# A change to a kernel

A Trainium2 kernel in raw Bass. Each change is traced through the code before it is run; then its result is given, and at the end why.

## The inputs

From the reference program:

~~~python
D_MODEL = 1024
BATCH = 1
SEQ = 128
DEPTH = 1
DEC_BATCH = 1
DEC_SEQ = 256
PAST_LEN = 128
GRID_W = 64
EPS = 1e-6
N_MOD = 6
A_HEADS = 8
A_HEAD_DIM = 64
A_V_DIM = 2 * A_HEAD_DIM
A_QK_W = A_HEADS * 2 * A_HEAD_DIM
A_V_W = A_HEADS * A_V_DIM
Q_BLOCK = 128
ROPE_BASE = 10000.0
S_INNER = 2 * D_MODEL
S_HEADDIM = 64
S_HEADS = S_INNER // S_HEADDIM
S_GROUPS = 4
S_HPG = S_HEADS // S_GROUPS
S_STATE = 128
S_CONV = 3
S_CHUNK = 128
S_CONV_CH = S_INNER + 2 * S_GROUPS * S_STATE
N_EXPERTS = 16
EC_FACTOR = 2
D_FF = 2 * D_MODEL
IN_SIZES = (A_QK_W, A_QK_W, A_V_W, S_INNER, S_CONV_CH, 2 * S_HEADS, 2 * D_MODEL)
IN_SPLIT = tuple(sum(IN_SIZES[:i + 1]) for i in range(len(IN_SIZES) - 1))
IN_WIDTH = sum(IN_SIZES)
kernel_name = 'hybrid_diffattn_ssd_ec_diffusion_step'
~~~

The reference program's inputs, by name, type and shape:

~~~text
x_prompt: float32 [1, 128, 1024]
x_sample: float32 [1, 256, 1024]
cache_k: float32 [1, 1, 128, 8, 128]
cache_v: float32 [1, 1, 128, 8, 128]
state_ssd: float32 [1, 1, 2, 32, 64, 128]
c: float32 [1, 1024]
c_ctx: float32 [1024]
w_ada: float32 [1, 1024, 6144]
b_ada: float32 [1, 6144]
g_pre_mix: float32 [1, 1024]
g_post_mix: float32 [1, 1024]
g_pre_ffn: float32 [1, 1024]
g_post_ffn: float32 [1, 1024]
w_in: float32 [1, 1024, 10304]
lam_q1: float32 [1, 64]
lam_k1: float32 [1, 64]
lam_q2: float32 [1, 64]
lam_k2: float32 [1, 64]
w_subln: float32 [1, 128]
conv_w: float32 [1, 3, 3072]
conv_b: float32 [1, 3072]
dt_bias: float32 [1, 2, 32]
a_log: float32 [1, 2, 32]
d_skip: float32 [1, 32]
w_ssd_norm: float32 [1, 2048]
w_o_attn: float32 [1, 1024, 1024]
w_o_ssd: float32 [1, 2048, 1024]
w_out: float32 [1, 1024, 1024]
w_router: float32 [1, 1024, 16]
w_gate: float32 [1, 16, 1024, 2048]
w_up: float32 [1, 16, 1024, 2048]
w_down: float32 [1, 16, 2048, 1024]
~~~

## The kernel

This version passes the check below. Parts that the changes do not touch are left out, as marked.

~~~python
import math
from contextlib import ExitStack
import numpy as np
import concourse.bass as bass
from concourse import mybir
F32 = mybir.dt.float32
U32 = mybir.dt.uint32
ALU = mybir.AluOpType
ACT = mybir.ActivationFunctionType
AX = mybir.AxisListType
P = 128
NT = 3
NTOK = NT * P
D = 1024
KT = D // P
EPS = 1e-6
CW = 512
A_HEADS, A_HD, A_VD = 8, 64, 128
S_INNER, S_HEADS, S_HD, S_GROUPS, S_STATE = 2048, 32, 64, 4, 128
S_HPG = S_HEADS // S_GROUPS
NE, CAP_P, CAP_S, D_FF = 16, 16, 32, 2048
CAP = CAP_P + CAP_S
HALF = P // 2
GE = 4
# ... lines 25 to 30 left out
FF_SLOTS = 6
C_ID, C_ON, C_TF, C_TB, C_COS, C_SIN, C_IO, C_END = 0, 128, 256, 384, 512, 768, 1024, 1026
HEAD_ORDER = np.arange(P).reshape(2, 2, 2, A_HD // 4).transpose(0, 2, 1, 3).reshape(P)
ADA_ORDER = (0, 2, 1, 3, 4, 5, 6, 7, 8, 9, 10, 11)
V_A, V_B, V_DT, V_AL, V_DS, V_END = 0, 96, 209, 273, 337, 369
def mixer_chunks():
    todo = [(("ada", n), "w_ada", ADA_ORDER[n] * CW, 0, slot) for n, slot in enumerate((0, 1, "a", "b"))]
    ring = [(("x", 4), "w_in", B0, 0), (("x", 5), "w_in", C0, 0)]
    for g in range(S_GROUPS):
# ... lines 40 to 55 stand in the diff
def by_partition(block):
    return block.reshape(KT, P, -1).transpose(1, 0, 2).reshape(P, -1)
def lay_out_small(inputs):
    def col(name):
        return np.asarray(inputs[name], np.float32).reshape(-1, P).T
    def row(name):
# ... lines 62 to 73 left out
def lay_out_weights(inputs):
# ... lines 75 to 80 left out
    gate, up, down = (np.asarray(inputs[n])[0] for n in ("w_gate", "w_up", "w_down"))
# ... lines 82 to 123 left out
        self.eng, self.sem, self.n = eng, sem, 0
# ... lines 125 to 129 left out
def build(nc, t_in, t_out, consts, scratch):
    ctx = ExitStack()
    with ctx:
        arena = ctx.enter_context(nc.sbuf_tensor("arena", [P, 53184], F32))
        psum = ctx.enter_context(nc.psum_tensor("psum", [P, 8, 512], F32))
        sems = {}
        def sem(name):
            if name not in sems:
                sems[name] = ctx.enter_context(nc.semaphore(name))
            return sems[name]
        def at(kib, *shape):
            n = int(np.prod(shape))
            off = int(kib * 256)
            assert off + n <= 53184, (kib, shape)
            v = arena[:, off:off + n]
            if len(shape) == 1:
                return v
            names = "abcd"[:len(shape)]
            return v.rearrange(f"p ({' '.join(names)}) -> p {' '.join(names)}",
                               **{k: s for k, s in zip(names[1:], shape[1:])})
        slots = [at(16 * s, KT, CW) for s in range(FF_SLOTS)]
        slot_pairs = [at(32 * s, 2, KT * CW) for s in range(FF_SLOTS // 2)]
        cst = at(96, C_END)
        ident, tri_f, tri_b = cst[:, C_ID:C_ID + P], cst[:, C_TF:C_TF + P], cst[:, C_TB:C_TB + P]
        ones = cst[:, C_ON:C_ON + P]
# ... lines 155 to 163 left out
        vec_a, vec_b = vecs[:, V_A:V_B], vecs[:, V_B:V_DT]
        dt_bias, a_neg, d_skip = vecs[:, V_DT:V_AL], vecs[:, V_AL:V_DS], vecs[:, V_DS:V_END]
        cond = at(109, KT, 32)
        mod = small(48, 2)
# ... lines 168 to 171 left out
        free_after_ssd = sm[0]
# ... lines 173 to 178 left out
        h1T = at(110, KT, NTOK)
        mergedT = at(122, KT, NTOK)
# ... lines 181 to 205 left out
        gsT = at(192.25, KT, NTOK)
# ... lines 207 to 210 left out
        gaT = at(190, KT, NTOK)
# ... lines 212 to 214 left out
        prob = at(71, 2, 2, NTOK)
        amix = at(77, 2, NTOK)
# ... lines 217 to 223 stand in the diff
        wr, wr_scaled = at(free_after_ssd, KT, NE), at(free_after_ssd + 0.5, 2, KT, NE)
        wr_shift, wr_bias = at(free_after_ssd + 1.5, 2, KT, NE), at(free_after_ssd + 2.5, 2, NE)
        l_bias = at(free_after_ssd + 2.625, 2, NE)
        lg, affin = at(free_after_ssd + 2.75, NT, NE), at(free_after_ssd + 3, NT, NE)
# ... lines 228 to 231 left out
        early_6, early_7a, early_7b = at(178, KT, CW), at(194, 6, CW), at(130, 2, CW)
# ... lines 233 to 242 left out
        sq_out = at(166, D)
        ysq_out = at(162, 2, CW)
# ... lines 245 to 251 stand in the diff
        diag = at(203.75, 2, 4, P)
# ... lines 253 to 259 stand in the diff
        chunk_no = {c[0]: n for n, c in enumerate(MIXER_CHUNKS)}
        chunk_slot = [c[4] for c in MIXER_CHUNKS]
        slot_load = [chunk_slot[:n].count(s_) for n, s_ in enumerate(chunk_slot)]
        last_in_slot = [max([m for m in range(n) if chunk_slot[m] == s_], default=None) for n, s_ in enumerate(chunk_slot)]
        AT = {}
        units = [(g, t) for g in range(S_GROUPS) for t in range(NT)]
        def beside(g, t):
            if g + 1 < S_GROUPS:
                return [[("x", g + 1, 0), ("x", g + 1, 1)], [("x", g + 1, 2), ("x", g + 1, 3), ("z", g + 1, 0)],
                        [("z", g + 1, 1), ("z", g + 1, 2)]][t]
# ... lines 270 to 283 stand in the diff
        beside_experts = {(n // 6, n % 6): p for n, p in enumerate(pieces, 4)}
        n_dispatch = len(beside_experts)
# ... lines 286 to 291 left out
        def place(n):
            if n == 15:
                return "ff_early6", 2, early_6
            s_, count = ((n - 9) % FF_SLOTS, 2) if n < 15 else ((n - 16) % FF_SLOTS, 3)
# ... lines 296 to 306 left out
        def _(pe):
            n_p, n_x, n_f, n_t = [0], [0], [0], [0]
            x_ring = [4, 4, 0]
            AT["chunk_end"] = {}
            def p_written():
                pe.wait_ge(sem("p_free"), n_p[0])
            def x_written():
                pe.wait_ge(sem("x_free"), n_x[0])
            def p_bank(k=1):
                n = n_p[0]
                n_p[0] += k
                if n + k > 4:
                    pe.wait_ge(sem("p_free"), n + k - 4)
                return psum[:, n % 4] if k == 1 else None
            def p_done(mm):
                mm.then_inc(sem("p_ready"), 1)
            def x_bank():
                n = n_x[0]
                n_x[0] += 1
                first, size, since = x_ring
                if n - since >= size:
                    pe.wait_ge(sem("x_free"), n - size + 1)
                return psum[:, first + (n - since) % size]
            def x_ring_is(first, size):
                x_written()
                x_ring[:] = first, size, n_x[0]
            def x_done(mm):
                mm.then_inc(sem("x_ready"), 1)
            def chunk(*key):
                n = chunk_no[key]
                slot = chunk_slot[n]
                pe.wait_ge(sem(f"w_in_slot{slot}"), 16 * (slot_load[n] + 1))
                return weight_slot[slot]
            def chunk_used(key, signal="p_ready", value=None):
                AT["chunk_end"][chunk_no[key]] = (signal, n_p[0] if value is None else value)
            def cm_tile(key, ct, src=None, by_block=False):
                src = h1T if src is None else src
# ... lines 344 to 364 left out
            def ada(n, b):
                w = chunk("ada", n)
                for k in range(KT):
                    q = k % 4
                    mm = pe.matmul(b[32 * q:32 * q + 32, :], cond[:, k, :], w[:, k, :], start=k < 4, stop=k >= 4,
                                   tile_position=(0, 32 * q))
                return mm
            def ada_cm(j):
# ... lines 373 to 382 stand in the diff
                ada_at.append(("p_free", n_p[0]))
            ada_at = []
            AT["ada_x"] = []
# ... lines 386 to 416 left out
            for ts in ((0,), (1, 2)):
                b = p_bank()
                for i, t in enumerate(ts):
                    for k in range(KT):
                        mm = pe.matmul(b[:, i * 64:(i + 1) * 64], h1T[:, k, t * P:(t + 1) * P], dt_w[:, k, :],
                                       start=k == 0, stop=k == KT - 1)
                p_done(mm)
# ... lines 424 to 429 stand in the diff
            for t in range(NT):
                transposes([BC[:, g, TOK[t]:TOK[t] + P] for g in range(4)])
            btm_at = n_x[0]
# ... lines 433 to 487 left out
                        pe.wait_ge(sem("x_free"), btm_at)
# ... lines 489 to 514 left out
                        pe.wait_ge(sem("x_free"), hT1_at)
# ... lines 516 to 524 left out
            pe.wait_ge(sem("x_free"), cm_at[5])
            for j in range(2):
                n0 = n_p[0]
                p_bank(4)
                for k2 in range(2):
# ... lines 530 to 532 left out
                    key = ("o_ssd", 2 * j + k2)
                    w = chunk(*key)
                    for ct in range(4):
# ... lines 536 to 539 left out
                        if k2 == 1:
                            p_done(mm)
                    if k2 == 1:
                        chunk_used(key)
# ... lines 544 to 578 stand in the diff
            assert n_p[0] % 2 == 0
            AT["attn"] = n_p[0]
            pe.wait_ge(sem("p_free"), AT["v"])
# ... lines 582 to 585 left out
            def scores(i):
                h, t = pairs[i]
                k0, kn = (0, P) if t == 0 else (P, NTOK)
# ... lines 589 to 608 left out
            for i in range(NA + 2):
                if i + 1 < NA:
                    if pairs[i + 1][1] == 0:
                        pe.wait_ge(sem("f_free"), ropes[2 * pairs[i + 1][0] + 1])
# ... lines 613 to 622 left out
                if i >= NA:
                    ct = i - NA
# ... lines 625 to 627 left out
                    pe.wait_ge(sem("x_free"), o_at[NA - 4])
                    out_of_attn(ct, range(KT - 1))
                if 1 <= i <= NA:
                    h, t = pairs[i - 1]
                    pe.wait_ge(sem("x_free"), aT_at[i - 1])
# ... lines 633 to 637 left out
                    x_done(mm)
                if 2 <= i <= NA + 1:
# ... lines 640 to 655 stand in the diff
                    if ct >= 2:
                        n = n_p[0]
                        p_bank()
# ... lines 659 to 679 left out
                        pe.wait_ge(sem("x_free"), x2_at[t, k // 4])
# ... lines 681 to 684 left out
            def mixer_out(t, j, between={}):
                w_o = chunk("out", j)
                n = 2 * TILES.index(t) + j
                if n >= 4:
                    pe.wait_ge(sem("yg_ready"), n - 3)
# ... lines 690 to 712 left out
            def sample_part(b, q, k):
                for t in (1, 2):
                    mm = pe.matmul(b[:, q * P:(q + 1) * P], x[:, t, k * P:(k + 1) * P], S0_s[:, t - 1, :],
                                   start=t == 1, stop=t == 2)
# ... lines 717 to 726 stand in the diff
            x_to_cm(0, 0)
# ... lines 728 to 734 stand in the diff
            for q in range(2):
                mm = sample_part(first_bank, q, q)
# ... lines 737 to 749 left out
            for half in range(2):
                b = p_bank() if half else x_bank()
                for q in range(4):
# ... lines 753 to 758 stand in the diff
            pe.wait_ge(sem("pads_zero"), 3)
            def piece(kind, n):
                number = piece_no[kind, n]
# ... lines 762 to 792 left out
            def combine(g, half):
# ... lines 794 to 799 left out
                for n, t in enumerate(TILES):
                    bank = combine_banks(g)[half][n]
# ... lines 802 to 807 left out
            def first_expert():
                x_in = xe0[:, :, 0, :]
# ... lines 810 to 815 left out
                for c in range(EC):
# ... lines 817 to 822 left out
                    elif c < 6:
                        pe.wait_ge(sem(f"ff_slot{c}"), 16)
                        w = slots[c]
                    else:
                        name, count, w = place(c)
# ... lines 828 to 834 stand in the diff
                        j, up = (c - 8) // 2, c % 2
                        bank, src, k0 = 5 + j, hT, KT * up
                    opens, closes = c < 8 or not up, c < 8 or up
# ... lines 838 to 851 left out
                    if c < 8:
                        mm.then_inc(sem("gu_ready" if up else "ff_used"), 1)
                        if up and j:
                            h_to_cm(j - 1)
                    else:
                        mm.then_inc(sem(f"d_ready{j}" if up else "ff_used"), 1)
                    if up:
                        piece_after(0, c // 2)
            def unit(m):
                if m >= FIRST_PAIR:
                    p, count = pair_place(m)
                    pe.wait_ge(sem(f"ff_pair{p}"), 16 * count)
                    return slots[2 * p], slots[2 * p + 1]
                for n in (2 * m, 2 * m + 1):
                    name, count, _ = place(n)
                    pe.wait_ge(sem(name), 16 * count)
# ... lines 868 to 975 left out
        def _(sp):
            sp.dma_start(vecs, t_in["vectors"]).then_inc(sem("vec_in"), 16)
            sp.dma_start(x_cm.rearrange("p k n -> p (k n)"), t_in["x_cm"]).then_inc(sem("x_in"), 16)
# ... lines 979 to 987 stand in the diff
                    sp.wait_ge(sem(name), value)
                sp.dma_start(weight_slot[slot].rearrange("p k n -> p (k n)"), mixer_w[n]).then_inc(sem(f"w_in_slot{slot}"), 16)
                if n == chunk_no["x", 4]:
                    sp.dma_start(lam_in.rearrange("p a d -> p (a d)"), t_in["lam"]).then_inc(sem("lam_in"), 16)
                if n == chunk_no["x", 5]:
                    sp.dma_start(dt_w.rearrange("p k n -> p (k n)"), dt_cols).then_inc(sem("dtw_in"), 16)
                    sp.dma_start(cst[:, C_TF:C_END], consts[:, C_TF:C_END]).then_inc(sem("const_rest"), 16)
# ... lines 995 to 997 left out
            def load_early(c, dst, k0, n=None):
                n_ = dst.shape[1]
                n = c if n is None else n
                sp.dma_start(dst.rearrange("p k n -> p (k n)"), expert_w[n // EC, n % EC // 2, :, n % 2, k0 * CW:(k0 + n_) * CW])\
                  .then_inc(sem(f"ff_early{c}"), 16)
            def chunk_used_up(c):
                if c >= 8 and c % 2:
                    sp.wait_ge(sem(f"d_ready{(c - 8) // 2}"), 1)
                elif c % 2:
                    sp.wait_ge(sem("gu_ready"), c // 2 + 1)
                else:
                    sp.wait_ge(sem("ff_used"), c // 2 + 1)
            def unit_used_up(m):
                e, u = divmod(m, 6)
                if e == NE - 1 and u == 2:
                    sp.wait_ge(sem("down_half"), e)
                elif u < 4:
                    sp.wait_ge(sem("up_ready" if u % 2 else "gate_ready"), 2 * e - 1 + u // 2)
                else:
                    sp.wait_ge(sem("down_ready" if u == 5 else "down_half"), e)
            used("o_attn", 0)
            load(0, 0)
            sp.wait_ge(sem("x_ready"), AT["aT_last"])
            load(4, 4)
# ... lines 1022 to 1037 stand in the diff
            load_early(8, early_8b, 4)
            for n in range(9, 15):
# ... lines 1040 to 1049 left out
            for m in range(FIRST_PAIR, 6 * NE):
                p, _ = pair_place(m)
                unit_used_up(m - 3)
                if m < 6 * NE - 3:
                    sp.dma_start(slot_pairs[p], expert_w[m // 6, m % 6]).then_inc(sem(f"ff_pair{p}"), 16)
# ... lines 1055 to 1058 left out
                else:
                    sp.dma_start(slots[2 * p].rearrange("p k n -> p (k n)"), expert_w[m // 6, m % 6, :, 0])\
                      .then_inc(sem(f"ff_pair{p}"), 16)
                    for h in range(2):
                        sp.dma_start(slots[2 * p + 1][:, 4 * h:4 * h + 4].rearrange("p k n -> p (k n)"),
                                     expert_w[m // 6, m % 6, :, 1, 4 * h * CW:4 * (h + 1) * CW])\
                          .then_inc(sem(f"ff_{'last' if m == 6 * NE - 1 else 'mid'}{h}"), 16)
            for n, t in enumerate(TILES[:2]):
                sp.wait_ge(sem("out_ready"), n + 1)
                sp.dma_start(t_out["xs"][0, (t - 1) * P:t * P, :], x[:, t, :]).then_inc(sem("x_stored"), 16)
            for h in range(2):
                sp.wait_ge(sem("out_ready"), NT + h)
                sp.dma_start(t_out["xp"][0][:, h * CW:(h + 1) * CW], x[:, 0, h * CW:(h + 1) * CW]).then_inc(sem("x_stored"), 16)
            sp.wait_ge(sem("x_stored"), 16 * (NT + 1))
# ... lines 1073 to 1086 left out
            pool.wait_ge(sem("x_free"), AT["csT"])
# ... lines 1088 to 1108 left out
                    pool.wait_ge(sem("x_ready"), AT["y"][u - 2])
# ... lines 1110 to 1144 left out
            pool.wait_ge(sem("x_ready"), AT["routed"])
# ... lines 1146 to 1152 left out
        def _(act):
            n_p, n_t, n_c = [0], [0], [0]
            use_of_conv = []
            def p_take():
                n = n_p[0]
                n_p[0] += 1
                act.wait_ge(sem("p_ready"), n + 1)
                return psum[:, n % 4]
            def p_free(ins):
                return ins.then_inc(sem("p_free"), 1)
# ... lines 1163 to 1169 left out
            act.wait_ge(sem("x_in"), 16)
            act.activation(x_sq.rearrange("p k n -> p (k n)"), x_cm.rearrange("p k n -> p (k n)"), ACT.Square)\
               .then_inc(sem("x_sq_ready"), 1)
            def ada(j):
                b = p_take()
                if j >= 2:
                    act.wait_ge(sem("x_ready"), AT["ada_x"][j - 2])
                p_free(act.activation(mod_rows[:, j % 2, :], b[:, :], ACT.Copy))
# ... lines 1178 to 1190 left out
                act.wait_ge(sem("p_free"), n_p[0])
# ... lines 1192 to 1203 left out
                act.wait_ge(sem("p_free"), n)
# ... lines 1205 to 1243 left out
            def distances(u):
                g, t = units[u]
                for d in range(2):
                    n = 2 * u + d
                    act.wait_ge(sem(f"cs_in{n % 4}"), 16 * (n // 4 + 1))
                    for h in range(S_HPG):
                        e_ = ebuf[:, n % 4, h, :]
                        last = act.activation(e_, e_, ACT.Identity, scale=-1.0,
                                              bias=cs[:, t, 32 * d + 8 * g + h:32 * d + 8 * g + h + 1])
                    last.then_inc(sem("d_ready"), 1)
            def decays(u):
# ... lines 1255 to 1257 left out
                act.activation(e_, e_, ACT.Exp, scale=-1.0).then_inc(sem("e_ready"), 1)
                act.wait_ge(sem("x_free"), AT["cb"][u])
                for h in range(S_HPG):
                    last = act.activation(ebuf[:, 2 * (u % 2) + 1, h, :], cbm[:, u % 2, 0, :], ACT.Copy,
                                          scale=dt[:, t, 8 * g + h:8 * g + h + 1])
                last.then_inc(sem("wf_ready"), 1)
# ... lines 1264 to 1276 left out
            for i in range(KT):
                b = p_take()
                if i >= 2:
# ... lines 1280 to 1286 stand in the diff
                act.wait_ge(sem("f_ready"), n_f[0])
                b = psum[:, 4]
                if kind in ("q", "k"):
                    i = n_rope[0]
                    n_rope[0] += 1
                    if i >= 2:
                        act.wait_ge(sem("rope_done"), i - 1)
                    act.activation((qT if kind == "q" else kT)[:, n, 0:P], b[:, 0:P], ACT.Copy)
                    act.activation(rope_raw[:, i % 2, :], b[:, P:NTOK], ACT.Copy).then_inc(sem("f_free"), 1)
                    act.wait_ge(sem("f_free"), n_f[0])
                    for p0 in range(0, P, 32):
                        p1 = p0 ^ 32
# ... lines 1299 to 1310 stand in the diff
                    b = p_take()
                    vb = 0 if t == 0 else t + 1
                    p_free(act.activation(vT[:, vb, j * CW:(j + 1) * CW], b[:, :], ACT.Copy))
# ... lines 1314 to 1325 left out
            for i in range(NA):
                if i + 1 < NA:
# ... lines 1328 to 1335 stand in the diff
                    act.wait_ge(sem("merged_ready"), KT + i - 1)
                p_free(act.activation(proj_tmp[:, i % 2, :], b[:, 0:NTOK], ACT.Copy, scale=0.5))
            def y_square(t, j):
                if t != TILES[0]:
                    act.wait_ge(sem("p_free"), n_p[0] - 1)
# ... lines 1341 to 1352 left out
            act.wait_ge(sem("x_free"), AT["oTa"])
# ... lines 1354 to 1359 left out
            l_exp(1)
# ... lines 1361 to 1368 stand in the diff
                n_ = GE * cap
                for q in range(4):
                    k = 4 * half + q
                    last = act.activation(xe0[:, k, :, o:o + cap], b[:, q * n_:(q + 1) * n_].rearrange("p (e c) -> p e c", c=cap),
# ... lines 1373 to 1379 left out
            def diagonals(n):
# ... lines 1381 to 1383 left out
                for q in range(4):
                    act.activation(diag[:, n % 2, q, :], ident, ACT.Copy,
                                   scale=gpost[:, KT + 4 * j + q, cnd:cnd + 1]).then_inc(sem("diag2_ready"), 1)
            def staged(e, bank, width, c0, qs=(0, 1)):
                i = e % GE
                for q in qs:
                    for dst, lo in ((stage_s, 0), (stage_p, CAP_S)):
                        cp = act.activation(dst[CAP_S * i:CAP_S * (i + 1), c0 + q * width:c0 + (q + 1) * width],
                                            psum[HALF * q + lo:HALF * q + lo + CAP_S, bank, 0:width], ACT.Copy)
                cp.then_inc(sem("stage_written"), 1)
# ... lines 1394 to 1400 stand in the diff
            act.wait_ge(sem("h_done"), 6)
            for e in range(1, NE):
# ... lines 1403 to 1405 left out
                for u in range(2):
# ... lines 1407 to 1409 left out
                    act.activation(sg_wide, psum[:, hidden_banks(e, u)[0], :], ACT.Silu).then_inc(sem("sg_wide_ready"), 1)
# ... lines 1411 to 1426 left out
        def _(dve):
            c = Count(dve, sem("dve_step"))
            n_x, n_t, n_c = [0], [0], [0]
            x_ring = [4, 4, 0]
            z_at = {}
            def x_take():
                n = n_x[0]
                n_x[0] += 1
                dve.wait_ge(sem("x_ready"), n + 1)
                first, size, since = x_ring
                return psum[:, first + (n - since) % size]
            def x_free(ins):
                return ins.then_inc(sem("x_free"), 1)
# ... lines 1440 to 1442 left out
            def x_settle():
                dve.wait_ge(sem("x_free"), n_x[0])
            def wide(v, n):
                return v.unsqueeze(2).broadcast_to([v.shape[0], v.shape[1], n])
# ... lines 1447 to 1465 left out
            for t in range(NT):
                dve.tensor_scalar(rdiag[:, t, :], ident, stat[:, t:t + 1], None, ALU.mult).then_inc(sem("rdiag_ready"), 1)
# ... lines 1468 to 1471 left out
            def ada_cm(s):
                j = ADA_ORDER[s]
                m4 = mod[:, 4 * j:4 * j + 4, :]
                b = x_take()
                parts = b[:, :].rearrange("p (a q r) -> p a r q", a=4, q=4)[:, :, 0:2, :]
# ... lines 1477 to 1482 stand in the diff
                return dve.tensor_copy(dst[:, KT + lo:KT + lo + n, :], mod[:, sh + lo:sh + lo + n, :])
            for half in range(2):
                ada_cm(2 * half)
# ... lines 1486 to 1499 left out
            dve.wait_ge(sem("x_ready"), n_x[0])
            for col in (0, P + 1, PAD + 1):
                last = dve.memset(raw2[:, :, col:col + 1], 0.0)
            last.then_inc(sem("pads_ready"), 1)
# ... lines 1504 to 1520 left out
            def items(todo):
                prev = None
                for it in [*todo, None]:
                    nxt = None
                    if it and it[0] == "x":
# ... lines 1526 to 1528 left out
                        nxt = (conv_out, i, BC[:, 4 * (it[1] - 4) + it[2], :] if it[1] >= 4 else xs[:, it[2], :])
                    elif it and it[0] == "z":
                        nxt = (z_out, it[1], it[2])
# ... lines 1532 to 1537 stand in the diff
            link(dve.tensor_tensor(dt, dt, bias3, ALU.add))
            link(dve.tensor_scalar(cs, dt, -1.0, None, ALU.mult))
# ... lines 1540 to 1551 left out
            link(dve.scalar_tensor_tensor(dt, dt, 0.0, e_cs, ALU.max, ALU.add))
            dve.wait_ge(sem("a_exp"), 1)
# ... lines 1554 to 1559 stand in the diff
            b = x_take()
            x_free(dve.tensor_copy(cs, b[:, 0:NT * 64].rearrange("p (t h) -> p t h", h=64)))
            b = x_take()
# ... lines 1563 to 1567 left out
            dve.wait_ge(sem("x_ready"), n_x[0])
# ... lines 1569 to 1679 left out
            dve.wait_ge(sem("stored"), 32 * S_GROUPS)
            dve.wait_ge(sem("p_free"), AT["gs"])
# ... lines 1682 to 1690 stand in the diff
                i = n_rope[0]
                n_rope[0] += 1
                dst = qT[:, h, P:NTOK] if kind == "q" else kT[:, h, 2 * P:4 * P]
# ... lines 1694 to 1708 left out
            def mix(j):
                n = keys(j)
                dve.wait_ge(sem("p_free"), AT["scores"][j] + 2)
# ... lines 1712 to 1719 left out
            for i in range(NA + 2):
# ... lines 1721 to 1728 left out
                if 1 <= i <= NA:
# ... lines 1730 to 1735 left out
                    dve.tensor_tensor_reduce(out=o_junk, in0=o_sb[:, j % 4, :], in1=o_sb[:, j % 4, :],
                                             scale=1.0 / A_VD, scalar=EPS, op0=ALU.mult, op1=ALU.add,
                                             accum_out=stat[:, 16 + j % 4:17 + j % 4]).then_inc(sem("oms_ready"), 1)
                if 2 <= i <= NA + 1:
# ... lines 1740 to 1747 stand in the diff
                    pw[0] += 1
                    dve.tensor_scalar(o_sb[:, j % 4, :], o_sb[:, j % 4, :], stat[:, 12 + j % 4:13 + j % 4], None, ALU.mult)\
# ... lines 1750 to 1766 left out
            def merge(i):
                dve.wait_ge(sem("p_free"), AT["attn_end"] + i + 1)
                tv = proj_tmp[:, i % 2, :]
                link(dve.scalar_tensor_tensor(tv, gaT[:, i, :], 1.0, tv, ALU.add, ALU.mult))
                dve.tensor_tensor(mergedT[:, i, :], mergedT[:, i, :], tv, ALU.add).then_inc(sem("merged_ready"), 1)
# ... lines 1772 to 1791 left out
                dve.wait_ge(sem("p_free"), at_)
                cols_ = slice(j * CW, (j + 1) * CW)
                dve.tensor_tensor(y[:, t, cols_], psum[:, (at_ - 1) % 4], Gb[:, min(t, 1), cols_], ALU.mult)\
                   .then_inc(sem("yg_ready"), 1)
            def y_mean(t):
                m = TILES.index(t)
                dve.wait_ge(sem("p_free"), AT["w_out"][2 * m + 1])
# ... lines 1799 to 1803 left out
                dve.wait_ge(sem("yg_ready"), 2 * m + 2)
# ... lines 1805 to 1871 left out
            x_turned(0, 0)
# ... lines 1873 to 1879 stand in the diff
            x_settle()
# ... lines 1881 to 1890 left out
            for k in range(4):
                last = dve.tensor_scalar(xe0[:, k, :, CAP_S:CAP], b[:, k * HALF:(k + 1) * HALF].rearrange("p (e c) -> p e c", c=CAP_P),
# ... lines 1893 to 1903 left out
            def piece(kind, n):
# ... lines 1905 to 1920 left out
                elif kind == "turn" and n < 2:
                    last = dve.tensor_copy(Gt_s[:, 2 * n:2 * n + 2, :].rearrange("p j t -> p (j t)"), b[:, :])
                elif kind == "turn":
                    last = dve.tensor_copy(Gt_p.rearrange("p j t -> p (j t)"), b[:, :])
                elif kind == "xe_s":
                    last = dve.tensor_scalar(xeT[:, n, :, 0:CAP_S], b[:, 0:(NE - GE) * CAP_S].rearrange("p (e c) -> p e c", c=CAP_S),
                                             aff2[:, n, 1:2], aff2[:, KT + n, 1:2], ALU.mult, ALU.add)
                elif kind == "xe_p":
                    m_ = (NE - GE) * CAP_P
                    for q in range(2):
                        k = 2 * n + q
                        last = dve.tensor_scalar(xeT[:, k, :, CAP_S:CAP], b[:, q * m_:(q + 1) * m_].rearrange("p (e c) -> p e c", c=CAP_P),
                                                 aff2[:, k, 0:1], aff2[:, KT + k, 0:1], ALU.mult, ALU.add)
                else:
                    last = dve.tensor_copy(Gb[:, n // 2, (n % 2) * CW:(n % 2 + 1) * CW], b[:, :])
                last.then_inc(sem("piece_free"), 1)
# ... lines 1937 to 1939 left out
            def combined(g, half):
                for n, t in enumerate(TILES):
                    dve.wait_ge(sem("comb_ready"), 6 * g + 3 * half + n + 1)
                    acc = y[:, t, half * CW:(half + 1) * CW]
                    bank = psum[:, combine_banks(g)[half][n], :]
                    if g == 0:
                        dve.tensor_copy(acc, bank).then_inc(sem("comb_done"), 1)
                    else:
                        dve.tensor_tensor(acc, acc, bank, ALU.add).then_inc(sem("comb_done"), 1)
            def first_hidden_to_cm(j):
                dve.wait_ge(sem("hT_psum"), j + 1)
                dve.tensor_copy(hT[:, 4 * j:4 * j + 4, :].rearrange("p (q a) s -> p a q s", a=2),
# ... lines 1952 to 1958 stand in the diff
                piece_after(0, j)
# ... lines 1960 to 2049 left out
~~~

## The check

Each version is built for the chip and then run in the instruction-level simulator with its race detector on. The run must end, and the outputs must be finite and agree with the reference within bounds. A version can fail by a data race, a semaphore race, a deadlock, NaN or inf, wrong values, a read of memory that it has not written, or a refusal by the build. The simulator fills memory that was never written with NaN and refuses most reads of bytes that still belong to an earlier tile.

## Change 1, to the kernel above

~~~diff
--- before.py
+++ after.py
@@ -40,16 +40,16 @@
         ring += [(("x", g), "w_in", X0 + g * CW, 0), (("z", g), "w_in", Z0 + g * CW, 0)]
     ring += [(("g", j), "w_in", GS0 + j * CW, 0) for j in range(2)]
     ring += [(("o_ssd", 2 * j + k), "w_o_ssd", j * CW, k) for j in range(2) for k in range(2)]
-    todo += [(*c, n % 2) for n, c in enumerate(ring)]
+    ring = [(*c, n % 2) for n, c in enumerate(ring)]
     def w_in(kind, j, slot):
         return (kind, j), "w_in", {"q": Q0, "k": K0, "v": V0, "ga": GA0}[kind] + j * CW, 0, slot
-    def ada(n, slot=3):
+    def ada(n, slot):
         return ("ada", n), "w_ada", ADA_ORDER[n] * CW, 0, slot
-    todo += [w_in("v", 0, 2), w_in("v", 1, 3), w_in("q", 0, 0), w_in("k", 0, 1), w_in("ga", 0, 2), ada(4), ada(5)]
-    todo += [w_in("q", 1, 0), ada(6), w_in("k", 1, 1), ada(7), w_in("ga", 1, 2), ada(8), ada(9)]
-    todo += [(("o_attn", 0), "w_o_attn", 0, 0, 0), ada(10)]
+    todo += [*ring[:2], ada(4, "d"), ada(5, "e"), *ring[2:-1]]
+    todo += [ada(6, 2), ada(7, 3), ada(8, "b"), ada(9, "f"), ada(10, "a"), ada(11, "g"), ring[-1]]
+    todo += [w_in("v", 0, 2), w_in("v", 1, 3), w_in("q", 0, 0), w_in("k", 0, 1), w_in("ga", 0, 2)]
+    todo += [w_in("q", 1, 0), w_in("k", 1, 1), w_in("ga", 1, 2), (("o_attn", 0), "w_o_attn", 0, 0, 0)]
     todo += [(("out", 0), "w_out", 0, 0, 2), (("o_attn", 1), "w_o_attn", CW, 0, 3), (("out", 1), "w_out", CW, 0, 1)]
-    todo += [ada(11, "c")]
     return todo
 MIXER_CHUNKS = mixer_chunks()
 EC = 12
@@ -217,7 +217,7 @@
         aT = at(80, 2, NTOK)
         o_sb = at(83, 4, P)
         o_junk = at(85, P)
-        proj_tmp = at(86, 2, NTOK)
+        proj_tmp, ssd_proj = at(86, 2, NTOK), at(free_after_ssd, 2, NTOK)
         x = at(110, NT, D)
         hT = at(122, 16, HALF)
         xe = at(126, KT, HALF)
@@ -245,7 +245,6 @@
         h_sb = at(156, 2, 2 * P)
         sg = at(158, 2, 2 * P)
         h_wide, sg_wide = at(156, CW), at(158, CW)
-        late_row = at(160, CW)
         Gb = at(170, 2, D)
         xeT = at(178, KT, NE - GE, CAP)
         Gt_p, Gt_s = at(196, 4, P), at(198, 4, 2 * P)
@@ -253,7 +252,8 @@
         yg = at(178, NT, D)
         mod_rows = at(89.25, 2, CW)
         weight_slot = {0: slots[0], 1: slots[1], 2: slots[2], 3: slots[3], "a": slots[4], "b": at(134, KT, CW),
-                       "c": early_6}
+                       "d": at(156, KT, CW), "e": at(73, KT, CW), "f": at(176.25, KT, CW), "g": slots[5]}
+        ada_part = at(205.5, CW)
         last_sq = at(32, 2, NT, CW)
         mixer_w, expert_w, dt_cols = t_in["mixer_chunks"], t_in["expert_chunks"], t_in["dt_columns"]
         NM = len(MIXER_CHUNKS)
@@ -270,14 +270,14 @@
             return [[("g", i) for i in range(3)], [("g", i) for i in range(3, 6)], [("g", 6), ("g", 7)]][t]
         pairs = [(h, t) for h in range(A_HEADS) for t in range(NT)]
         NA = len(pairs)
-        middle, ending = {}, {}
+        middle = {}
         for h in range(A_HEADS - 1):
             middle[3 * h], middle[3 * h + 1], middle[3 * h + 2] = ("q", h + 1), ("k", h + 1), ("ga", h)
-            if 1 <= h <= 5:
-                ending[3 * h] = ("ada", 3 + h)
-        middle[NA - 3], middle[NA - 2], middle[NA - 1] = ("ada", 9), ("ga", 7), ("ada", 10)
-        def modulations(i):
-            return [work[i][1] for work in (middle, ending) if i in work and work[i][0] == "ada"]
+        middle[NA - 2] = ("ga", 7)
+        def ada_sums(n):
+            return weight_slot[chunk_slot[chunk_no["ada", n]]][:, 0:2, :]
+        def ada_rows(n):
+            return weight_slot[chunk_slot[chunk_no["ada", n]]][:, 2, :]
         TILES = (1, 2, 0)
         pieces = [("index", "s"), ("index", "p"), ("turn", 0), ("turn", 1), ("turn", 2)]
         pieces += [("xe_s", k) for k in range(KT)] + [("xe_p", n) for n in range(KT // 2)]
@@ -373,10 +373,26 @@
                 pe.wait_ge(sem(ada_at[j][0]), ada_at[j][1])
                 b = x_bank()
                 for ct in range(4):
-                    row = late_row if j == 11 else mod_rows[:, j % 2]
-                    mm = pe.transpose(b[:, ct * P:(ct + 1) * P], row[:, ct * P:(ct + 1) * P], ident)
+                    mm = pe.transpose(b[:, ct * P:(ct + 1) * P], mod_rows[:, j % 2, ct * P:(ct + 1) * P], ident)
                 x_done(mm)
                 AT["ada_x"].append(n_x[0])
+            def ada_summed(n):
+                pe.wait_ge(sem("ada_step"), 16 * (n - 2))
+                b = x_bank()
+                for q in range(4):
+                    mm = pe.matmul(b[32 * q:32 * q + 32, :], ones[:, 0:32], ada_sums(n + q // 2)[:, q % 2, :],
+                                   start=True, stop=True, tile_position=(0, 32 * q))
+                x_done(mm)
+                summed_at[n] = n_x[0]
+            def ada_turned(n):
+                pe.wait_ge(sem("x_free"), summed_at[n])
+                b = x_bank()
+                for ct in range(4):
+                    mm = pe.transpose(b[:, ct * P:(ct + 1) * P], ada_rows(n)[:, ct * P:(ct + 1) * P], ident)
+                x_done(mm)
+                for m in (n, n + 1):
+                    chunk_used(("ada", m), "x_ready", n_x[0])
+            summed_at = {}
             def first_ada(n):
                 p_done(ada(n, p_bank()))
                 chunk_used(("ada", n))
@@ -424,6 +440,9 @@
             AT["dt"] = n_p[0]
             for ct in range(4):
                 cm_tile(("x", 0), ct)
+                if ct == 1:
+                    ada_summed(4)
+            ada_turned(4)
             x_items = {0: n_t[0] + 4}
             n_t[0] += 7
             pe.wait_ge(sem("t_used"), after_bc)
@@ -544,35 +563,39 @@
                     else:
                         mm.then_inc(sem("half_used"), 1)
                         chunk_used(key, "half_used", j + 1)
+                    if j and k2 == 0:
+                        ada_summed(6)
+            ada_turned(6)
+            ada_summed(8)
             fills = []
             def fill(kind, n):
                 if n_f[0]:
                     pe.wait_ge(sem("f_free"), n_f[0])
                 n_f[0] += 1
                 b = psum[:, 4]
-                if kind == "ada":
-                    ada(n, b).then_inc(sem("f_ready"), 1)
-                    chunk_used((kind, n), "f_ready", n_f[0])
-                    ada_at.append(("f_free", n_f[0]))
-                else:
-                    key = (kind, n // 4)
-                    w = chunk(*key)
-                    for k in range(KT):
-                        mm = pe.matmul(b[:, 0:NTOK], w[:, k, n % 4 * P:(n % 4 + 1) * P], h1T[:, k, :],
-                                       start=k == 0, stop=k == KT - 1)
-                    mm.then_inc(sem("f_ready"), 1)
-                    if n % 4 == 3:
-                        chunk_used(key, "f_ready", n_f[0])
+                key = (kind, n // 4)
+                w = chunk(*key)
+                for k in range(KT):
+                    mm = pe.matmul(b[:, 0:NTOK], w[:, k, n % 4 * P:(n % 4 + 1) * P], h1T[:, k, :],
+                                   start=k == 0, stop=k == KT - 1)
+                mm.then_inc(sem("f_ready"), 1)
+                if n % 4 == 3:
+                    chunk_used(key, "f_ready", n_f[0])
                 if kind in ("q", "k"):
                     ropes.append(n_f[0])
                     AT["qk_last"] = n_f[0]
             ropes = []
-            x_ring_is(5, 3)
             AT["v0"] = n_p[0]
             for t in range(NT):
                 tm_tile(("v", 0), t)
+                if t == 0:
+                    ada_turned(8)
+            ada_summed(10)
             for t in range(NT):
                 tm_tile(("v", 1), t)
+                if t == 0:
+                    ada_turned(10)
+                    x_ring_is(5, 3)
                 if t < 2:
                     fill(("q", "k")[t], 0)
             AT["v"] = n_p[0]
@@ -640,16 +663,13 @@
                     pe.wait_ge(sem("on_ready"), i - 1)
                     transposes([o_sb[:, (i - 2) % 4, :]])
                     o_at.append(n_x[0])
-                for n in modulations(i - 1):
-                    ada_cm(n)
-                if i in ending:
-                    fill(*ending[i])
             def spread(n):
                 pe.wait_ge(sem("diag_ready"), 4 * (n + 1))
                 b = x_bank()
                 x_done(pe.matmul(b[:, :], ones, diag[:, n % 2].rearrange("p q r -> p (q r)"), start=True, stop=True))
             AT["oTa"] = n_x[0]
             AT["aT_last"] = aT_at[-1]
+            pe.wait_ge(sem("f_free"), n_f[0])
             x_ring_is(4, 4)
             for j in range(2):
                 for ct in range(4 * j, 4 * j + 4):
@@ -717,10 +737,6 @@
                 return mm
             mixer_out(0, 0, {2: turn_sample, 6: lambda: router(2)})
             mixer_out(0, 1, {2: sample_affinity})
-            pe.wait_ge(sem("yg_ready"), 3)
-            p_done(ada(11, p_bank()))
-            chunk_used(("ada", 11))
-            ada_at.append(("p_free", n_p[0]))
             pe.wait_ge(sem("idx_ready"), 1)
             b = x_bank()
             x_done(pe.matmul(b[:, 0:GE * CAP_S], ones[0:NE, :], idx0_s[0:NE, :], start=True, stop=True))
@@ -728,7 +744,6 @@
             x_to_cm(0, 1)
             router(0)
             AT["routed"] = n_x[0]
-            ada_cm(11)
             pe.wait_ge(sem("yg_ready"), 6)
             pe.wait_ge(sem("S0_ready"), 2)
             first_bank = p_bank()
@@ -753,6 +768,7 @@
                     k = 4 * half + q
                     mm = pe.matmul(b[:, q * HALF:(q + 1) * HALF], x[:, 0, k * P:(k + 1) * P], S0_p, start=True, stop=True)
                 (p_done if half else x_done)(mm)
+            assert (n_p[0] - 1) % 4 == 0
             pe.wait_ge(sem("p_free"), n_p[0] - 1)
             first_half_at = n_x[0]
             pe.wait_ge(sem("x_free"), first_half_at)
@@ -828,7 +844,7 @@
                         pe.wait_ge(sem(name), 16 * count)
                     if c < 8:
                         j, up = c // 2, c % 2
-                        bank, src, k0 = 2 * up + j % 2, x_in, 0
+                        bank, src, k0 = 2 * up + 1 - j % 2, x_in, 0
                         if not up:
                             pe.wait_ge(sem("h_done"), j + 1)
                     else:
@@ -979,9 +995,11 @@
             def used(*key):
                 name, value = AT["chunk_end"][chunk_no[key]]
                 sp.wait_ge(sem(name), value)
-            for n in range(NM - 1):
+            for n in range(NM):
                 slot, m = chunk_slot[n], last_in_slot[n]
-                if slot in (2, 3) and m is None:
+                if n == chunk_no["ada", 5]:
+                    used("ada", 2)
+                if n == chunk_no["ada", 6]:
                     sp.wait_ge(sem("ssd_over"), 1)
                 if m is not None:
                     name, value = AT["chunk_end"][m]
@@ -1022,16 +1040,14 @@
             used("o_attn", 1)
             load(3, 3)
             sp.wait_ge(sem("attn_over"), 1)
-            sp.dma_start(early_6.rearrange("p k n -> p (k n)"), mixer_w[NM - 1]).then_inc(sem("w_in_slotc"), 16)
             load(5, 5)
+            load_early(6, early_6, 0)
             load_early(7, early_7a, 0)
             used("out", 0)
             load(2, 2)
             used("out", 1)
             load(1, 1)
             load_early(7, early_7b, 6)
-            used("ada", 11)
-            load_early(6, early_6, 0)
             sp.wait_ge(sem("yg_ready"), 6)
             load_early(8, early_8a, 0)
             sp.wait_ge(sem("x_free"), AT["routed"])
@@ -1280,7 +1296,7 @@
                     act.wait_ge(sem("merged_ready"), i - 1)
                 else:
                     act.wait_ge(sem("ssd_over"), 1)
-                p_free(act.activation(proj_tmp[:, i % 2, :], b[:, 0:NTOK], ACT.Copy, scale=0.5))
+                p_free(act.activation(ssd_proj[:, i % 2, :], b[:, 0:NTOK], ACT.Copy, scale=0.5))
             n_f, n_rope = [0], [0]
             def filled(kind, n):
                 n_f[0] += 1
@@ -1299,12 +1315,7 @@
                         last = act.activation(rope_partner[p0:p0 + 32, i % 2, :], rope_raw[p1:p1 + 32, i % 2, :], ACT.Copy)
                     last.then_inc(sem("partner_ready"), 1)
                     return
-                elif kind == "ga":
-                    last = act.activation(gaT[:, n, :], b[:, 0:NTOK], ACT.Tanh, scale=0.5)
-                else:
-                    act.wait_ge(sem("x_ready"), AT["ada_x"][n - 2])
-                    last = act.activation(mod_rows[:, n % 2, :], b[:, :], ACT.Copy)
-                last.then_inc(sem("f_free"), 1)
+                act.activation(gaT[:, n, :], b[:, 0:NTOK], ACT.Tanh, scale=0.5).then_inc(sem("f_free"), 1)
             act.wait_ge(sem("merged_ready"), KT)
             for j in range(2):
                 for t in range(NT):
@@ -1328,8 +1339,6 @@
                     exps(i + 1)
                 if i in middle:
                     filled(*middle[i])
-                if i in ending:
-                    filled(*ending[i])
             for i in range(KT):
                 b = p_take()
                 if i >= 2:
@@ -1361,8 +1370,6 @@
             l_exp(2)
             y_square(0, 0)
             y_square(0, 1)
-            b = p_take()
-            p_free(act.activation(late_row, b[:, :], ACT.Copy))
             x_square(0)
             def to_experts(half, cnd, o, cap):
                 b = p_take()
@@ -1394,7 +1401,7 @@
             for j in range(4):
                 act.wait_ge(sem("gu_ready"), j + 1)
                 act.wait_ge(sem("h_done"), j + 1)
-                act.activation(sg[:, j % 2, :], psum[:, j % 2, 0:2 * P], ACT.Silu).then_inc(sem("sg_ready"), 1)
+                act.activation(sg[:, j % 2, :], psum[:, 1 - j % 2, 0:2 * P], ACT.Silu).then_inc(sem("sg_ready"), 1)
             for j in range(2):
                 act.wait_ge(sem(f"d_ready{j}"), 1)
                 staged(0, 5 + j, 2 * P, j * CW)
@@ -1477,6 +1484,37 @@
                 x_free(dve.tensor_reduce(m4, parts, AX.X, ALU.add))
                 x_settle()
                 link(dve.tensor_tensor(m4, m4, wide(vec_a[:, 4 * j:4 * j + 4], 2), ALU.add))
+            ada_ops = [(n, k, c_) for n in range(4, 12) for k in range(KT) for c_ in (1, 0)]
+            ada_done = [0]
+            def ada_steps(count):
+                for i in range(ada_done[0], ada_done[0] + count):
+                    n, k, c_ = ada_ops[i]
+                    slot = chunk_slot[chunk_no["ada", n]]
+                    w, by = weight_slot[slot], cond[:, k, c_:c_ + 1]
+                    if (k, c_) == (0, 1):
+                        dve.wait_ge(sem(f"w_in_slot{slot}"), 16 * (slot_load[chunk_no["ada", n]] + 1))
+                    if k == 0:
+                        if i:
+                            dve.wait_ge(sem("ada_step"), i)
+                        dve.tensor_scalar(w[:, 0, :] if c_ == 0 else ada_part, w[:, 0, :], by, None, ALU.mult)\
+                           .then_inc(sem("ada_step"), 1)
+                    else:
+                        so_far = w[:, 0, :] if c_ == 0 else ada_part
+                        dve.wait_ge(sem("ada_step"), i - 1)
+                        dve.scalar_tensor_tensor(w[:, 1, :] if (k, c_) == (KT - 1, 1) else so_far, w[:, k, :], by, so_far,
+                                                 ALU.mult, ALU.add).then_inc(sem("ada_step"), 1)
+                ada_done[0] += count
+            def ada_row(n):
+                b = x_take()
+                x_free(dve.tensor_copy(ada_rows(n), b[:, :]))
+            def ada_out(n):
+                b = x_take()
+                parts = b[:, :].rearrange("p (a q r) -> p a q r", a=4, q=4)
+                for m in (n, n + 1):
+                    j, q = ADA_ORDER[m], 2 * (m - n)
+                    last = dve.tensor_tensor(mod[:, 4 * j:4 * j + 4, :], parts[:, :, q:q + 2, 0],
+                                             wide(vec_a[:, 4 * j:4 * j + 4], 2), ALU.add)
+                x_free(last)
             def affine(dst, sc, sh, gain, lo=0, n=KT):
                 dve.scalar_tensor_tensor(dst[:, lo:lo + n, :], mod[:, sc + lo:sc + lo + n, :], 1.0,
                                          wide(vec_a[:, gain + lo:gain + lo + n], 2), ALU.add, ALU.mult)
@@ -1532,6 +1570,10 @@
                     if prev:
                         prev[0](*prev[1:])
                     prev = nxt
+                    if it and it[0] == "x" and it[1] >= 4:
+                        ada_steps(4)
+                    if it == ("x", 0, 2):
+                        ada_row(4)
             items([("x", 4 + j, c_) for j in range(2) for c_ in range(4)])
             dve.wait_ge(sem("p_free"), AT["dt"])
             bias3 = dt_bias.unsqueeze(1).broadcast_to([P, NT, 64])
@@ -1554,6 +1596,7 @@
             link(dve.tensor_scalar(a_neg, a_neg, -1.0, None, ALU.mult))
             dve.tensor_tensor(tmp_a, dt, a_neg.unsqueeze(1).broadcast_to([P, NT, 64]), ALU.mult).then_inc(sem("da_ready"), 1)
             items([("x", 0, c_) for c_ in range(4)])
+            ada_out(4)
             for t in range(NT):
                 b = x_take()
                 x_free(dve.tensor_copy(BTM[:, t, :], b[:, :]))
@@ -1682,9 +1725,22 @@
             x_settle()
             dve.memset(lam_t[:, 6:7], 0.0).then_inc(sem("ssd_over"), 1)
             for i in range(KT):
+                if i == 4:
+                    ada_steps(18)
+                    ada_row(6)
+                    ada_steps(4)
                 dve.wait_ge(sem("p_free"), AT["gs"] + i + 1)
-                dve.scalar_tensor_tensor(mergedT[:, i, :], gsT[:, i, :], 1.0, proj_tmp[:, i % 2, :],
+                dve.scalar_tensor_tensor(mergedT[:, i, :], gsT[:, i, :], 1.0, ssd_proj[:, i % 2, :],
                                          ALU.add, ALU.mult).then_inc(sem("merged_ready"), 1)
+                ada_steps((7, 7, 7, 11, 7, 7, 6, 0)[i])
+            ada_out(6)
+            ada_steps(6)
+            ada_row(8)
+            ada_steps(6)
+            ada_out(8)
+            ada_steps(10)
+            ada_row(10)
+            ada_out(10)
             x_ring[:] = 5, 3, n_x[0]
             n_rope = [0]
             def rope(kind, h):
@@ -1740,8 +1796,6 @@
                     h, t = divmod(i - 2, NT)
                     b = x_take()
                     x_free(dve.tensor_scalar(oTa[:, h, t * P:(t + 1) * P], b[:, 0:P], vec_b[:, 112:113], None, ALU.mult))
-                for n in modulations(i - 1):
-                    ada_cm(n)
                 if 1 <= i <= NA:
                     j = i - 1
                     dve.wait_ge(sem("pow_done"), pw[0] + 1)
@@ -1873,7 +1927,6 @@
             x_turned(0, 1)
             x_mean(0)
             logits(0)
-            ada_cm(11)
             affinity(0)
             b = x_take()
             x_free(dve.tensor_copy(affT[0:NE, 0:P], b[0:NE, 0:P]))
@@ -1952,7 +2005,7 @@
                                 psum[:, 4, 0:2 * P].rearrange("p (a q s) -> p a q s", a=2, q=2)).then_inc(sem("hT_done"), 1)
             for j in range(4):
                 dve.wait_ge(sem("sg_ready"), j + 1)
-                dve.tensor_tensor(h_sb[:, j % 2, :], sg[:, j % 2, :], psum[:, 2 + j % 2, 0:2 * P], ALU.mult)\
+                dve.tensor_tensor(h_sb[:, j % 2, :], sg[:, j % 2, :], psum[:, 3 - j % 2, 0:2 * P], ALU.mult)\
                    .then_inc(sem("h_done"), 1)
                 if j:
                     first_hidden_to_cm(j - 1)
~~~

### Trace

1. The hunks, in order.
 - Chunk list: `ada(4)`/`ada(5)` go to new slots "d"/"e" after `ring[:2]`; `ada(6)`..`ada(11)` go to 2, 3, "b", "f", "a", "g" before `ring[-1]`.
 - `ssd_proj` at `free_after_ssd`; `late_row` dropped; slots "d" 156–172, "e" 73–89, "f" 176.25–192.25, "g" 80–96 KiB; `ada_part` 205.5–207.5.
 - `ending`/`modulations` removed; `ada_sums` and `ada_rows` added.
 - PE: `ada_summed`, `ada_turned`, their call sites, a simpler `fill`, `x_ring_is(5, 3)` moved, an `f_free` wait added, `ada(11)` removed, an assert, swapped first-expert banks.
 - SP: loop over `NM`, guards at `ada` 5 and 6, `early_6` loaded sooner.
 - ACT: `ssd_proj`, no ada fills, no late row, swapped bank.
 - DVE: `ada_steps`, `ada_row`, `ada_out` and calls; `ada_cm` calls removed; swapped bank.

2. Step counts. `ada_ops` has 8·8·2 = 128 entries, 16 per chunk. Eight items of x4/x5 run `ada_steps(4)`: 32. `ada_summed(4)` waits 16·2 = 32. Merge trips 0..3 add 7+7+7+11 = 32, giving 64, which is the wait of `ada_summed(6)`. At i=4: +18 = 82, then +4 = 86, +7 = 93. Trips 5, 6, 7 give 100, 106, 106. Then +6 = 112, +6 = 118, +10 = 128. `ada_summed(8)` waits 96 and `ada_summed(10)` waits 128. All are reached and no index passes 127.

3. Does the DVE chain race with itself? The Trainium skill says that a same-engine read after write on this engine needs a semaphore. Op i with k>0 waits `ada_step >= i - 1`, so ops 0..i-2 are complete, and op i-2 last wrote the same `so_far`. At k=0, c_=0, `w[:, 0, :]` is overwritten in place while op i-1 reads it; that op waits `i`, so op i-1 is complete. The next chunk's first op rewrites `ada_part` after a wait for all i. The write to `w[:, 1, :]` at (7, 1) comes long after k=1 read it. The DMA wait at (0, 1) counts `slot_load + 1`: 16 for slots 2, 3, d–g, and 32 for the second loads of "a" and "b". The chain is ordered.

4. Arithmetic. `w[:, 0]` ends as condition 0 and `w[:, 1]` as condition 1. `ones[:, 0:32]` sums over partitions into quadrant q, rhs chunk `n + q // 2`, row `q % 2`. Each matmul is `start=True, stop=True` on its own quadrant, and the skill's PSUM page has clearing confined to bank × written quadrants. The output is 512 fp32, one bank. After transposing, `parts[:, :, q:q + 2, 0]` with q = 0 or 2 gives [P, 4, 2], conditions 0 and 1 of chunks n and n+1. `mod[:, 4j:4j+4, :]` has that shape, and `vec_a` is widened to 2. In `ada_out` only `in0` is in PSUM. The values match the old `ada_cm`.

5. Order of x banks at chunk 4. PE: x0 ct 0, 1, `ada_summed(4)`, ct 2, 3, `ada_turned(4)`, then BC transposes. DVE: `ada_row(4)` in the trip of ("x", 0, 2), `ada_out(4)` after the items, then the BTM takes. Can `ada_turned(4)` block? It waits only for `ada_row(4)`'s increment, which needs nothing later than the x0 tiles. The row copy overwrites `w[:, 2]` after PE saw all 32 steps, and PE transposes it after `x_free`. No circle.

6. Order at 6..11. PE: o_ssd 0, 1, 2, `ada_summed(6)`, o_ssd 3, turned 6, summed 8, v0 t0, turned 8, v0 t1–2, summed 10, v1 t0, turned 10. DVE takes row 6, out 6, row 8, out 8, row 10, out 10: the same sequence.
 - DVE at i=4 needs chunks 8 and 9 (ops 64–81). SP issues 6..11 after `ssd_over`, which DVE has raised already; slots "b" and "a" wait for ada 3 and 2, long used.
 - SP's o_ssd 2 precedes ada 6 and waits for o_ssd 0's use, which needs no ada.
 - o_ssd 3 follows ada 11; `ada_row(6)` needs only `ada_summed(6)`, issued before o_ssd 3.
 - v0 in slot 2 waits for turned 6, which PE issues before v0 is wanted. Trips i ≤ 5 reach 100, so summed 8 is not held by `ada_out(6)`; turned 6 is already queued ahead of it.
 - turned 8 needs row 8, after step 112; summed 10 needs out 8, whose transpose is already issued.
 No deadlock.

7. Bank 4. `fill` writes `psum[:, 4]`, which is also in the 4,4 ring. `x_ring_is(5, 3)` calls `x_written()` after turned 10, so DVE's `ada_out(10)` has freed everything before the first fill in the same trip. DVE switches its ring after `ada_out(10)`, at the same count. After attention, `pe.wait_ge(sem("f_free"), n_f[0])` replaces the order that the removed `ada_at` wait gave, before `x_ring_is(4, 4)`. No collision.

8. Fill bookkeeping. `middle` now lacks only the ada entries; ga 0..6 at 3h+2 and ga 7 at NA-2 = 22 remain. ACT's `filled` and DVE's removed `modulations` lose matching uses, so f and x counts stay aligned.

9. The p ring loses one bank, that of `ada(11)`, and ACT loses the matching `p_take`. Mixer outputs n=4, 5 reuse the banks of 0, 1 with `yg_ready` 1, 2; the next bank, formerly ada 11's, is now `first_bank` under `yg_ready >= 6`. The last bank moves from 1 to 0, which the assert states. `p_free >= n_p - 1` leaves only bank 0 pending, and first-expert j=0 now uses banks 1 and 3. The readers are `1 - j % 2` and `3 - j % 2`, writer `2 * up + 1 - j % 2`: gate 1, 0 and up 3, 2. They agree. j=1 in bank 0 sits behind the same `h_done` wait that bank 1 had.

10. Overlaps in space. "e" 73–89 overlaps "a" 64–80: `used("ada", 2)` precedes it, and ada 10 in "a" follows `ssd_over`, raised after `ada_out(4)` consumed "e". "g" 80–96 covers `proj_tmp` at 86–89, and ssd projections now use `ssd_proj`. The attention buffers at 71–89 are written after score matmuls, which follow turned 10 on PE; matmuls complete in program order per the skill's TensorE page. "f" overlaps `gaT` at 190, which is filled only in attention. `diag` overlaps `ada_part` but belongs to the phase after attention. `early_6` occupies the bytes that "c" took at the same `attn_over`, so its earlier load meets no new tenant.

11. `ssd_proj` shares `free_after_ssd` with `wr`, `wr_scaled` and others. Is `wr` loaded while `ssd_proj` is live? The loading line is left out, and so are the early tenants of 156–172, 73–89 and 205.5–207.5. ACT's write waits `ssd_over`, and trips i ≥ 2 wait `merged_ready` i-1, so the two halves themselves are guarded.

12. Do later readers of `mod` see completed writes? `ada_out` no longer links, but `x_free` from its last instruction passes through `x_written()` on PE, and later DVE takes wait on PE increments after that. The removed settles in attention and before `affinity(0)` leave no printed reader bare.

13. Weighing: counts, ring orders, bank swap and semaphore chains all close. The riskiest new access is the in-place DVE accumulation in the weight slots, closed by `dve.wait_ge(sem("ada_step"), i - 1)`. What remains is unseen placement, chiefly `ssd_proj` beside the `wr` load; a fault there would be a data race. The forecast is a pass.

Verdict before the run: it passes the check (chance of passing: 72 in 100).

### Result

The version passed the check. It also gave the right result on a Trainium2 chip.

## Why change 1 passed

A near version failed with a data race:

~~~text
RaceCondition: Single-core race (core 0)
WRITE(arena) without proper synchronization with prior op WRITE(arena) that updates w_in_slotg to 16, but this WRITE only waited on w_in_slotg >= 0. The prior op is SDMA packets on HWDGE queue of SP (qSPDynamicHW) engines 0,1,2,3,4,5,6,7,8,9,10,11,12,13,14,15 (#31 on engine 0).
Prior Instruction I-4370 :  SP DMACopy out=[dt.float32@arena_set+20480:[[53184, 128], [1, 4096]]] in=[dt.float32@in_mixer_chunks_set+13631488:[[4096, 128], [1, 4096]]] queue=qSPDynamicHW mode=Copy oob_is_err=True cce_op=AluOpType.bypass single_packet=False ant_dge_precooked=True  update:S[w_in_slotg]+=16
[cut]
~~~

From that version to this one:

~~~diff
--- before.py
+++ after.py
@@ -218,5 +218,5 @@
         o_sb = at(83, 4, P)
         o_junk = at(85, P)
-        proj_tmp = at(86, 2, NTOK)
+        proj_tmp, ssd_proj = at(86, 2, NTOK), at(free_after_ssd, 2, NTOK)
         x = at(110, NT, D)
         hT = at(122, 16, HALF)
@@ -670,4 +670,5 @@
             AT["oTa"] = n_x[0]
             AT["aT_last"] = aT_at[-1]
+            pe.wait_ge(sem("f_free"), n_f[0])
             x_ring_is(4, 4)
             for j in range(2):
@@ -1296,5 +1297,5 @@
                 else:
                     act.wait_ge(sem("ssd_over"), 1)
-                p_free(act.activation(proj_tmp[:, i % 2, :], b[:, 0:NTOK], ACT.Copy, scale=0.5))
+                p_free(act.activation(ssd_proj[:, i % 2, :], b[:, 0:NTOK], ACT.Copy, scale=0.5))
             n_f, n_rope = [0], [0]
             def filled(kind, n):
@@ -1730,5 +1731,5 @@
                     ada_steps(4)
                 dve.wait_ge(sem("p_free"), AT["gs"] + i + 1)
-                dve.scalar_tensor_tensor(mergedT[:, i, :], gsT[:, i, :], 1.0, proj_tmp[:, i % 2, :],
+                dve.scalar_tensor_tensor(mergedT[:, i, :], gsT[:, i, :], 1.0, ssd_proj[:, i % 2, :],
                                          ALU.add, ALU.mult).then_inc(sem("merged_ready"), 1)
                 ada_steps((7, 7, 7, 11, 7, 7, 6, 0)[i])
~~~

The easiest place to break was space: slot "g" is `slots[5]`, 80–96 KiB, and `proj_tmp = at(86, 2, NTOK)` occupies 86–89 KiB inside it. The SSD projections are written and merged while `("ada", 11)` sits in "g" or is still arriving. For the first four projections ACT's writes wait on `p_ready` and on `ssd_over` or `merged_ready`, none of which follows that load; the load itself needs only `ssd_over` and its place in SP's queue.

`ssd_proj` at `free_after_ssd` keeps those writes out of the slot. `proj_tmp` serves again only after attention, behind `ada_turned(10)` on the PE.

The near run shows what this prevents. The prior write goes to offset 20480, which is 80 KiB, from source offset 13631488, which is 26 × 524288; entry 26 of the new chunk list is `("ada", 11)`. The second writer is cut from the message; likely it is ACT's copy into `proj_tmp[:, i % 2, :]`, whose floats 22016–22783 lie within 20480–24575 and which has no wait on `w_in_slotg`.

In the kernel before the change no mixer chunk used `slots[5]`, and its expert load came after `attn_over`. The deciding rule, from the code and the message, is that a write to loaded bytes must be ordered with the load.

The trace in hindsight. Step 10 decided it: "g" covers `proj_tmp` at 86–89 and the SSD projections now use `ssd_proj`, which is the near version's fault. Step 13 nevertheless named the in-place DVE accumulation as the riskiest access.

Recounted: steps reach 64, 82, 86, 93, 100, 106, 112, 118 and 128; the banks of the first expert are 1, 0 and 3, 2.

Step 11 rested on left-out lines for `wr` beside `ssd_proj` and for earlier tenants of the new slots; the pass settles that in the simulator, and the chip run gave the right result. Step 12 argued the order of later `mod` readers only broadly.

To carry over. When a prefetch is moved earlier into a buffer that was idle in that phase, list every scratch view inside its byte range that is written or read between the load and the last read of the loaded data, and keep it out of the buffer or order its writes and reads all before the load or all after that last read.
